# A change to a kernel

A Trainium2 kernel in raw Bass for eight cores. Each change is traced through the code before it is run; then its result is given, and at the end why.

## The inputs

From the reference program:

~~~python
D_MODEL = 1024
BATCH = 4
SEQ = 4096
DEPTH = 1
C_CONV = D_MODEL
CONV_WIDTH = 31
POOL_WINDOWS = (2, 4, 8, 16)
N_POOL_GROUPS = len(POOL_WINDOWS)
C_POOL = D_MODEL
POOL_GROUP = C_POOL // N_POOL_GROUPS
N_BRANCHES = 2
D_FF = 4 * D_MODEL
IN_COLS = 2 * C_CONV + C_POOL + N_BRANCHES * D_MODEL
RMS_EPS = 1e-6
LN_EPS = 1e-5
kernel_name = "hybrid_conv_pool_gated_block"
def setup_inputs(seed: int = 0) -> dict:
    key = jax.random.key(seed)
    ks = jax.random.split(key, 20)
    f32 = jnp.float32
    nrm = lambda k, shape, s: jax.random.normal(k, shape, f32) * s
    return {
        "x": jax.random.normal(ks[0], (BATCH, SEQ, D_MODEL), f32),
        "mix_pre_g": 1.0 + nrm(ks[1], (D_MODEL,), 0.05),
        "w_in": nrm(ks[2], (D_MODEL, IN_COLS), D_MODEL ** -0.5),
        "dw_kernel": nrm(ks[3], (CONV_WIDTH, C_CONV), CONV_WIDTH ** -0.5),
        "dw_bias": nrm(ks[4], (C_CONV,), 0.02),
        "conv_ln_g": 1.0 + nrm(ks[5], (C_CONV,), 0.05),
        "conv_ln_b": nrm(ks[6], (C_CONV,), 0.02),
        "w_conv_out": nrm(ks[7], (C_CONV, D_MODEL), C_CONV ** -0.5),
        "pool_w": nrm(ks[8], (N_POOL_GROUPS, POOL_GROUP, POOL_GROUP), POOL_GROUP ** -0.5),
        "pool_scale": 1.0 + nrm(ks[9], (C_POOL,), 0.1),
        "w_pool_out": nrm(ks[10], (C_POOL, D_MODEL), C_POOL ** -0.5),
        "w_o": nrm(ks[11], (D_MODEL, D_MODEL), D_MODEL ** -0.5),
        "mix_post_g": 1.0 + nrm(ks[12], (D_MODEL,), 0.05),
        "mlp_pre_g": 1.0 + nrm(ks[13], (D_MODEL,), 0.05),
        "w_ff1": nrm(ks[14], (D_MODEL, D_FF), D_MODEL ** -0.5),
        "w_ff2": nrm(ks[15], (D_FF, D_MODEL), D_FF ** -0.5),
        "mlp_post_g": 1.0 + nrm(ks[16], (D_MODEL,), 0.05),
    }
~~~

## The kernel

This version passes the check below.

~~~python
import numpy as np
from contextlib import ExitStack
import concourse.bass as bass
import concourse.mybir as mybir
from concourse.bass_utils import run_bass_kernel_spmd
F32 = mybir.dt.float32
BF16 = mybir.dt.bfloat16
AF = mybir.ActivationFunctionType
ALU = mybir.AluOpType
H = 32
NT = 2048
TT = H + NT
DM = 1024
NCORES = 8
RMS_EPS = 1e-6
LN_EPS = 1e-5
POOL_W = (2, 4, 8, 16)
ZW = NT + 512
OFF_U, U_N = 0, 8 * NT
OFF_Z, Z_N = OFF_U + U_N, 8 * ZW
OFF_R, R_N = OFF_Z + Z_N, 8 * NT
OFF_S, S_N = OFF_R + R_N, 3 * 8192
OFF_C, C_N = OFF_S + S_N, 13824
ARENA_N = OFF_C + C_N
class KB:
    ENG = ("pe", "act", "dve", "pool", "sp")
    N_DMA_SEM = 16
    def __init__(self, nc):
        self.nc = nc
        self.q = {e: [] for e in self.ENG}
        self.count = {e: 0 for e in self.ENG}
        self.last_write = {}
        self.readers = {}
        self.waited = {e: {} for e in self.ENG}
        self.dma_val = [0] * self.N_DMA_SEM
        self.dma_next = 0
        self.n_sw = 0
        self.ranges = {}
        self.over = {}
    def reg(self, name, *pieces):
        self.ranges[name] = pieces
        self.over[name] = []
        for n2, p2 in self.ranges.items():
            if n2 != name and any(a < c + d and c < a + b for a, b in pieces for c, d in p2):
                self.over[name].append(n2)
                self.over[n2].append(name)
    def disjoint(self, names):
        for n in names:
            self.over[n] = [m for m in self.over[n] if m not in names]
    def _need(self, eng, ev, waits):
        sk, v = ev
        if sk == "pe" and eng == "pe":
            return
        if self.waited[eng].get(sk, 0) >= v:
            return
        self.waited[eng][sk] = v
        waits[sk] = max(waits.get(sk, 0), v)
    def _clobbers(self, w):
        return [n for n in self.over.get(w, ()) if n in self.last_write or n in self.readers]
    def op(self, eng, fn, reads=(), writes=(), dma=False, after=()):
        waits = {}
        for ev in after:
            self._need(eng, ev, waits)
        writes = list(writes)
        extra = []
        for w in writes:
            extra.extend(self._clobbers(w))
        for r in reads:
            ev = self.last_write.get(r)
            if ev is not None:
                self._need(eng, ev, waits)
            if isinstance(r, tuple) and r[0] == "ps":
                for ev in self.readers.get(r, ()):
                    if ev[0] != eng:
                        self._need(eng, ev, waits)
        for w in writes + extra:
            ev = self.last_write.get(w)
            if ev is not None:
                self._need(eng, ev, waits)
            for ev in self.readers.get(w, ()):
                self._need(eng, ev, waits)
        if dma and eng == "pool":
            ev = (("w", self.n_sw), 16)
            self.n_sw += 1
        elif dma:
            slot = self.dma_next
            self.dma_next = (self.dma_next + 1) % self.N_DMA_SEM
            if self.dma_val[slot] > 0:
                self._need(eng, (("d", slot), self.dma_val[slot]), waits)
            self.dma_val[slot] += 16
            ev = (("d", slot), self.dma_val[slot])
        else:
            self.count[eng] += 1
            ev = (eng, self.count[eng])
        self.q[eng].append((waits, fn, ev, dma))
        for w in writes:
            self.last_write[w] = ev
            self.readers[w] = []
        for w in extra:
            self.last_write.pop(w, None)
            self.readers.pop(w, None)
        for r in reads:
            self.readers.setdefault(r, []).append(ev)
        return ev
    def final_wait(self, eng, resources):
        waits = {}
        for r in resources:
            ev = self.last_write.get(r)
            if ev is not None:
                self._need(eng, ev, waits)
        self.q[eng].append((waits, None, None, False))
    def emit(self, sems, block):
        deco = {"pe": block.tensor, "act": block.scalar, "dve": block.vector,
                "pool": block.gpsimd, "sp": block.sync}
        needed = {e: set() for e in self.ENG}
        for e in self.ENG:
            for waits, fn, ev, dma in self.q[e]:
                for sk, v in waits.items():
                    if sk in needed:
                        needed[sk].add(v)
        rank = {e: {v: i + 1 for i, v in enumerate(sorted(needed[e]))} for e in self.ENG}
        for e in self.ENG:
            items = self.q[e]
            def body(h, items=items):
                for waits, fn, ev, dma in items:
                    for sk, v in waits.items():
                        h.wait_ge(sems[sk], rank[sk][v] if sk in rank else v)
                    if fn is None:
                        continue
                    inst = fn(h)
                    if dma:
                        inst.then_inc(sems[ev[0]], 16)
                    elif ev[1] in rank[ev[0]]:
                        inst.then_inc(sems[ev[0]], 1)
            deco[e](body)
def build_program():
    nc = bass.Bass("TRN2", target_bir_lowering=False)
    def din(name, shape):
        return nc.dram_tensor(name, shape, F32, kind="ExternalInput").ap()
    xh = din("xh", [TT, DM])
    w_in = din("w_in", [DM, 5120])
    w_conv_out = din("w_conv_out", [DM, DM])
    pool_wt = din("pool_wt", [4, 256, 256])
    w_pool_out = din("w_pool_out", [DM, DM])
    w_o = din("w_o", [DM, DM])
    w_ff1 = din("w_ff1", [DM, 4096])
    w_ff2 = din("w_ff2", [4096, DM])
    vecs = din("vecs", [128, 24])
    gbd = din("gb", [5, DM])
    identd = din("ident", [128, 128])
    pmd = din("pm", [128, 4 * 304])
    convw = din("convw", [8, 128, 16 * 3 * 128])
    out = nc.dram_tensor("out", [NT, DM], F32, kind="ExternalOutput").ap()
    hal = nc.dram_tensor("hal", [2, H, 512], BF16, kind="Internal").ap()
    with ExitStack() as es:
        T = lambda name, shape, dt: es.enter_context(nc.sbuf_tensor(name, shape, dt))
        arena = T("arena", [128, ARENA_N], BF16)
        uth = T("uth", [128, 8, H], BF16)
        xb = T("xb", [128, 3, DM], BF16)
        gb = T("gbt", [128, 2, DM], F32)
        tmpA = T("tmpA", [128, 4, 512], F32)
        sm = T("sm", [128, 48], F32)
        bst = T("bst", [128, 16, 12], F32)
        mv = T("mv", [128, 16, 2], F32)
        rsd = T("rsd", [128, 2, 16], F32)
        epst = T("epst", [128, 2], F32)
        vec = T("vec", [128, 24], F32)
        identb = T("identb", [128, 128], BF16)
        pmb = T("pmb", [128, 4, 304], BF16)
        UH = gb[:, 0, 128:256].bitcast(BF16).rearrange("p (h m g) -> p h m g", h=2, m=2)
        junk = T("junkb", [128, DM], BF16)
        ps = es.enter_context(nc.psum_tensor("ps", [128, 8, 512], F32))
        kb = KB(nc)
        def aview(off, cnt, **dims):
            v = arena[:, off:off + cnt]
            if dims:
                names = list(dims)
                pat = "p (" + " ".join(names) + ") -> p " + " ".join(names)
                v = v.rearrange(pat, **{k: dims[k] for k in names[:-1]})
            return v
        uT = aview(OFF_U, U_N, k=8, t=NT)
        zt = aview(OFF_Z, Z_N, k=8, t=ZW)
        ru = aview(OFF_R, R_N, k=8, t=NT)
        S = [aview(OFF_S + i * 8192, 8192, k=8, n=1024) for i in range(3)]
        wp = aview(OFF_R, 8192, k=8, n=1024)
        ptm = aview(OFF_R + 8192, 8 * 1024, b=8, n=1024)
        pth = aview(OFF_C + 12288, 1024)
        xs = aview(OFF_C, 6 * 2048).bitcast(F32).rearrange("p (b n) -> p b n", b=6)
        UTt = [aview(OFF_C + b * 2304, 2304, g=16, m=144) for b in range(2)]
        Wc = [aview(OFF_C + 4608 + b * 3072, 3072, g=8, d=3, n=128) for b in range(3)]
        wgc = aview(OFF_C, 8192, k=8, n=1024)
        XT_OFF = [OFF_C + 8192, OFF_C + 10240, OFF_S + 4096, OFF_S + 6144]
        xt = [aview(o, 2048).bitcast(F32) for o in XT_OFF]
        t3v = [[aview(XT_OFF[0], 2048, r=16, m=128)], [aview(XT_OFF[1], 2048, r=16, m=128)],
               [xb[:, 0:2, :].rearrange("p b (r m) -> p (b r) m", m=128)],
               [xb[:, 2, :].rearrange("p (r m) -> p r m", m=128), aview(OFF_C + 12288, 1024, r=8, m=128)]]
        hT = aview(OFF_S, 4096, k=8, t=512)
        pwf = arena[:, OFF_Z:OFF_Z + Z_N].bitcast(F32).rearrange("p (k t) -> p k t", k=8)[:, :, 0:256]
        pws = xb[:, 0:2, :].rearrange("p b (k n) -> p (b k) n", k=4)
        def reg_cols(name, off, row, c0, n):
            kb.reg(name, *[(off + k * row + c0, n) for k in range(8)])
        for j in range(16):
            reg_cols(("ut", j), OFF_U, NT, 128 * j, 128)
        kb.reg("uT", (OFF_U, U_N))
        for b in range(4):
            for k in range(8):
                kb.reg(("z", b, k), (OFF_Z + k * ZW + 512 * (b + 1), 512))
                kb.reg(("m1", b, k), (OFF_Z + k * ZW + 512 * b, 512))
        kb.reg("pwf", *[(OFF_Z + k * ZW, 512) for k in range(8)])
        for h in range(4):
            kb.reg(("wp", h), *[(OFF_R + k * 1024 + h * 256, 256) for k in range(8)])
        for c in range(4):
            kb.reg(("pth", c), (OFF_C + 12288 + 256 * c, 256))
        for b in range(8):
            kb.reg(("ptm", b), (OFF_R + 8192 + b * 1024, 1024))
        for h in range(2):
            for r in range(16):
                kb.reg(("utm", h, r), (OFF_R + 4 * h * NT, 4 * NT))
        for cc in range(8):
            kb.reg(("um", cc), (OFF_R + cc * NT, NT))
            for q in range(4):
                kb.reg(("cv", cc, q), (OFF_R + cc * NT, NT))
            kb.reg(("s", cc), (OFF_R + cc * NT, NT))
        for h in range(2):
            kb.reg(("wglu", h), *[(OFF_S + h * 8192 + k * 1024, 512) for k in range(8)])
            kb.reg(("wglu2", h), *[(OFF_S + h * 8192 + k * 1024 + 512, 512) for k in range(8)])
        kb.reg("wgp", (OFF_S, 8192))
        kb.reg("wco", (OFF_S + 8192, 8192))
        kb.reg("wo", (OFF_S + 16384, 8192))
        for k in range(8):
            kb.reg(("w2", k), (OFF_S + 16384 + k * 1024, 1024))
        for b in range(6):
            kb.reg(("xs", b), (OFF_C + b * 2048, 2048))
        for b in range(2):
            kb.reg(("UT", b), (OFF_C + b * 2304, 2304))
            kb.reg(("UTh", b), (OFF_C + b * 2304, 2304))
            kb.disjoint([("UT", b), ("UTh", b)])
        for b in range(3):
            kb.reg(("Wc", b), (OFF_C + 4608 + b * 3072, 3072))
        kb.reg("wgc", (OFF_C, 8192))
        for b in range(4):
            kb.reg(("xt", b), (XT_OFF[b], 2048))
            kb.reg(("hT", b), (OFF_S, 4096))
        kb.disjoint([("hT", b) for b in range(4)])
        kb.reg(("t3", 0, 0), (XT_OFF[0], 2048))
        kb.reg(("t3", 1, 0), (XT_OFF[1], 2048))
        kb.reg(("t3", 3, 1), (OFF_C + 12288, 1024))
        kb.reg(("t3", 2, 0), (ARENA_N, 2048))
        kb.reg(("t3", 3, 0), (ARENA_N + 2048, 1024))
        for b in range(3):
            kb.reg(("xb", b), (ARENA_N + b * 1024, 1024))
        kb.reg(("gb", 0), (ARENA_N + 4096, 2048))
        for h in range(2):
            kb.reg(("UH", h), (ARENA_N + 4096 + 256 + 128 * h, 128))
        for h in range(2):
            for mh in range(2):
                kb.reg(("uhx", h, mh), (ARENA_N + 4096 + 128 * h, 128))
            kb.disjoint([("uhx", h, 0), ("uhx", h, 1)])
        for h in range(2):
            kb.reg(("xth", h), (XT_OFF[1] + h * 1024, 1024))
        kb.disjoint([("utm", h, r) for h in range(2) for r in range(16)])
        kb.disjoint([("cv", cc, q) for cc in range(8) for q in range(4)])
        def ff1_base(c):
            return (OFF_U if c % 2 == 0 else OFF_R) + (c // 2) * 512
        def ff1_view(c):
            return (uT if c % 2 == 0 else ru)[:, :, (c // 2) * 512:(c // 2) * 512 + 512]
        for c in range(8):
            reg_cols(("ff1", c), ff1_base(c), NT, 0, 512)
        FF2_SLOT = {(0, 0): ("z", 4), (0, 1): ("z", 0), (0, 2): ("z", 1), (0, 3): ("z", 2),
                    (1, 0): ("z", 3), (1, 1): ("s", 8192), (1, 2): ("s", 12288), (1, 3): ("s", 20480)}
        def ff2_view(hh, i):
            kind, v = FF2_SLOT[(hh, i)]
            if kind == "z":
                return zt[:, :, v * 512:(v + 1) * 512]
            return aview(OFF_S + v, 4096, f=8, n=512)
        for (hh, i), (kind, v) in FF2_SLOT.items():
            if kind == "z":
                reg_cols(("ff2", hh, i), OFF_Z, ZW, v * 512, 512)
            else:
                kb.reg(("ff2", hh, i), (OFF_S + v, 4096))
        def h1_off(f):
            if f < 16:
                return OFF_C + f * 512
            if f < 24:
                return OFF_S + 4096 + (f - 16) * 512
            return OFF_S + 16384 + (f - 24) * 512
        for f in range(32):
            kb.reg(("h1", f), (h1_off(f), 512))
        def h1v(f):
            return aview(h1_off(f), 512)
        st = {"bank": 0, "k": 0, "alt": 0, "xi": 0, "ti": 0}
        def nb():
            b = st["bank"]
            st["bank"] = (b + 1) % 8
            return b
        def PSK(b):
            return ("ps", b)
        def alt():
            st["alt"] ^= 1
            return "act" if st["alt"] else "dve"
        def nti(n=4):
            st["ti"] = (st["ti"] + 1) % n
            return st["ti"]
        def MM(out_ap, lhsT, rhs, start, stop, reads, writes, skip=False):
            kb.op("pe", lambda e: e.matmul(out_ap, lhsT=lhsT, rhs=rhs, start=start, stop=stop, skip_group_check=skip), reads=reads, writes=writes)
        def TR(out_ap, in_ap, ident_ap, reads, writes):
            kb.op("pe", lambda e: e.transpose(out_ap, in_ap, ident_ap), reads=reads, writes=writes)
        def ACT(out_ap, in_ap, func, reads, writes, bias=None, scale=None, accum=None):
            kw = {}
            if bias is not None:
                kw["bias"] = bias
            if scale is not None:
                kw["scale"] = scale
            if accum is not None:
                kw["accum_out"] = accum
            kb.op("act", lambda e: e.activation(out=out_ap, in_=in_ap, func=func, **kw), reads=reads, writes=writes)
        def TTOP(eng, out_ap, in0, in1, op, reads, writes):
            kb.op(eng, lambda e: e.tensor_tensor(out=out_ap, in0=in0, in1=in1, op=op), reads=reads, writes=writes)
        def TS(eng, out_ap, in0, s1, op0, reads, writes, s2=None, op1=None):
            kw = {} if op1 is None else {"op1": op1}
            kb.op(eng, lambda e: e.tensor_scalar(out=out_ap, in0=in0, scalar1=s1, scalar2=s2, op0=op0, **kw), reads=reads, writes=writes)
        def STT(out_ap, in0, scalar, in1, op0, op1, reads, writes):
            kb.op("dve", lambda e: e.scalar_tensor_tensor(out=out_ap, in0=in0, scalar=scalar, in1=in1, op0=op0, op1=op1),
                  reads=reads, writes=writes)
        def RECIP(out_ap, in_ap, reads, writes):
            kb.op("dve", lambda e: e.reciprocal(out_ap, in_ap), reads=reads, writes=writes)
        def COPY(eng, out_ap, in_ap, reads, writes):
            if eng == "act":
                ACT(out_ap, in_ap, AF.Copy, reads, writes)
            else:
                kb.op(eng, lambda e: e.tensor_copy(out_ap, in_ap), reads=reads, writes=writes)
        def DMA(eng, out_ap, in_ap, reads, writes, after=()):
            return kb.op(eng, lambda e: e.dma_start(out=out_ap, in_=in_ap), reads=reads, writes=writes, dma=True, after=after)
        def DTR(out_ap, in_ap, reads, writes):
            return kb.op("sp", lambda e: e.dma_start(out=out_ap, in_=in_ap, transpose=True), reads=reads, writes=writes, dma=True)
        def wload(sl_ap, src_ap, keys, after=()):
            return DMA("pool", sl_ap, src_ap, [], keys, after=after)
        w_in_v = w_in.rearrange("(k p) n -> p k n", p=128)
        wco_v = w_conv_out.rearrange("(k p) n -> p k n", p=128)
        wpo_v = w_pool_out.rearrange("(k p) n -> p k n", p=128)
        wo_v = w_o.rearrange("(k p) n -> p k n", p=128)
        wff1_v = w_ff1.rearrange("(k p) n -> p k n", p=128)
        wff2_v = w_ff2.rearrange("(f p) n -> p f n", p=128)
        xmain = xh[H:TT, :].rearrange("(j p) n -> j p n", p=128)
        omain = out.rearrange("(j p) n -> j p n", p=128)
        def vcol(base, cc):
            return vec[:, base + cc:base + cc + 1]
        def next_k():
            k = st["k"]
            st["k"] = (k + 1) % 16
            return k
        def rstd_col(P, k):
            ACT(sm[:P, 16 + k:17 + k], sm[:P, k:k + 1], AF.Sqrt, [("sm", k), "eps0"], [("sm", 16 + k)],
                bias=epst[:P, 0:1], scale=1.0 / DM)
            RECIP(sm[:P, 32 + k:33 + k], sm[:P, 16 + k:17 + k], [("sm", 16 + k)], [("sm", 32 + k)])
            return sm[:P, 32 + k:33 + k], ("sm", 32 + k)
        def norm_part(P, src_ap, src_key, gslot):
            k = next_k()
            bi = st["xi"]
            st["xi"] = (bi + 1) % 3
            ACT(junk[:P, :], src_ap, AF.Square, [src_key], ["junkb", ("sm", k)], accum=sm[:P, k:k + 1])
            rs, rsk = rstd_col(P, k)
            STT(xb[:P, bi, :], src_ap, rs, gb[:P, gslot, :], ALU.mult, ALU.mult, [src_key, rsk, ("gb", gslot)], [("xb", bi)])
            return bi
        def transp_part(P, bi, evict):
            b = nb()
            psb = ps[:, b, :].bitcast(BF16)
            for kc in range(8):
                TR(psb[:, kc * 128:kc * 128 + P], xb[:P, bi, kc * 128:(kc + 1) * 128], identb[:P, :P],
                   [("xb", bi), "identb"], [PSK(b)])
            evict(b, psb)
        ORDER = [0, 1, 2, 3, 4, 5, -1] + list(range(6, 16))
        def x_stage(j, after=()):
            b = ORDER.index(j) % 6
            if j < 0:
                return DMA("sp", xs[:H, b, :], xh[0:H, :], [], [("xs", b)], after=after)
            return DMA("sp", xs[:, b, :], xmain[j], [], [("xs", b)], after=after)
        def a_norm(j):
            P = H if j < 0 else 128
            n = ORDER.index(j)
            bis[j] = norm_part(P, xs[:P, n % 6, :], ("xs", n % 6), 0)
            if n + 6 < len(ORDER):
                x_stage(ORDER[n + 6], [wp_ev[3]] if n == 0 else [])
        def a_transp(j, bi):
            if j < 0:
                transp_part(H, bi, lambda b, psb: COPY(
                    "dve", uth[:], psb.rearrange("p (k t) -> p k t", k=8)[:, :, 0:H], [PSK(b)], ["uth"]))
            else:
                transp_part(128, bi, lambda b, psb: COPY(
                    "dve", uT[:, :, 128 * j:128 * j + 128], psb.rearrange("p (k t) -> p k t", k=8), [PSK(b)], [("ut", j)]))
        pbank = {}
        def a_proj(j, c):
            hh = c // 2
            if c % 2 == 0:
                pbank[(j, hh)] = nb()
            b = pbank[(j, hh)]
            for kc in range(8):
                MM(ps[:, b, (c % 2) * 256:(c % 2) * 256 + 256], uT[:, kc, 128 * j:128 * j + 128], wp[:, kc, c * 256:(c + 1) * 256],
                   kc == 0, kc == 7, [("ut", j), ("wp", c)], [PSK(b)])
            if c % 2:
                COPY("act", ptm[:, j % 8, hh * 512:(hh + 1) * 512], ps[:, b, :], [PSK(b)], [("ptm", j % 8)])
        def a_proj_halo():
            b = nb()
            for kc in range(8):
                for c in range(4):
                    MM(ps[32 * c:32 * c + H, b, 0:256], uth[:, kc, :], wp[:, kc, c * 256:(c + 1) * 256], kc == 0, kc == 7,
                       ["uth", ("wp", c)], [PSK(b)], True)
            for c in range(4):
                COPY(alt(), pth[:H, c * 256:(c + 1) * 256], ps[32 * c:32 * c + H, b, 0:256], [PSK(b)], [("pth", c)])
        def a_projh(j, hh):
            b = nb()
            for kc in range(8):
                MM(ps[:, b, :], uT[:, kc, 128 * j:128 * j + 128], wp[:, kc, hh * 512:(hh + 1) * 512], kc == 0, kc == 7,
                   [("ut", j), ("wp", 2 * hh), ("wp", 2 * hh + 1)], [PSK(b)])
            COPY("act", ptm[:, j % 8, hh * 512:(hh + 1) * 512], ps[:, b, :], [PSK(b)], [("ptm", j % 8)])
        def a_pool(t4, cc):
            bz = nb()
            g = cc // 2
            cs = slice(cc * 128, (cc + 1) * 128)
            if t4 == 0:
                MM(ps[:, bz, 0:16], pth[:H, cs], pmb[:H, g, 288:304], True, False, [("pth", g), "pmb"], [PSK(bz)], True)
            else:
                MM(ps[:, bz, 0:16], ptm[:, (4 * t4 - 1) % 8, cs], pmb[:, g, 272:288], True, False, [("ptm", (4 * t4 - 1) % 8), "pmb"], [PSK(bz)], True)
            for i in range(4):
                j = 4 * t4 + i
                a0 = 0 if j == 0 else 144
                n = 128 if i == 3 else 144
                MM(ps[:, bz, i * 128:i * 128 + n], ptm[:, j % 8, cs], pmb[:, g, a0:a0 + n], False, i == 3, [("ptm", j % 8), "pmb"], [PSK(bz)], True)
            COPY(("dve", "act")[cc % 2], zt[:, cc, 512 + 512 * t4:1024 + 512 * t4], ps[:, bz, :], [PSK(bz)], [("z", t4, cc)])
        DMA("act", gb[0:1, 1, :], gbd[0:1, :], [], [("gb", 1)])
        DMA("sp", tmpA[:, 1, 0:128], identd, [], [("tmpA", 1)])
        x_ev = {0: x_stage(0), 1: x_stage(1)}
        wp_ev = [wload(wp[:, :, c * 256:(c + 1) * 256], w_in_v[:, :, 2048 + c * 256:2048 + (c + 1) * 256], [("wp", c)]) for c in range(4)]
        for j, before in ((2, 0), (3, 1), (4, 2), (5, 3)):
            x_ev[j] = x_stage(j, [x_ev[before]])
        DMA("sp", vec[:], vecs, [], ["vec"])
        kb.op("dve", lambda e: e.memset(tmpA[0:1, 0, 0:128], 1.0), writes=[("tmpA", 0)])
        kb.op("dve", lambda e: e.memset(epst[:, 0:1], RMS_EPS), writes=["eps0"])
        kb.op("dve", lambda e: e.memset(epst[:, 1:2], LN_EPS), writes=["eps1"])
        ACT(sm[:, 31:32], epst[:, 0:1], AF.Sqrt, ["eps0"], [("sm", 31)])
        COPY("dve", identb[:], tmpA[:, 1, 0:128], [("tmpA", 1)], ["identb"])
        for hh in range(2):
            MM(ps[:, hh, :], tmpA[0:1, 0, 0:128], gb[0:1, 1, hh * 512:(hh + 1) * 512], True, True, [("tmpA", 0), ("gb", 1)], [PSK(hh)])
            COPY("dve", gb[:, 0, hh * 512:(hh + 1) * 512], ps[:, hh, :], [PSK(hh)], [("gb", 0)])
        st["bank"] = 2
        wload(pmb[:].rearrange("p g n -> p (g n)"), pmd, ["pmb"])
        def glu_load(h):
            wload(S[h][:, :, 0:512], w_in_v[:, :, h * 512:(h + 1) * 512], [("wglu", h)])
            wload(S[h][:, :, 512:1024], w_in_v[:, :, 1024 + h * 512:1024 + (h + 1) * 512], [("wglu2", h)])
        glu_load(0)
        wload(S[2], wpo_v, [("w2", k) for k in range(8)])
        glu_load(1)
        bis = {}
        def a_t(j):
            a_transp(j, bis[j])
        a_norm(0)
        a_t(0)
        a_norm(1)
        a_proj(0, 0)
        a_t(1)
        a_norm(2)
        a_proj(1, 0)
        a_t(2)
        a_norm(3)
        for j in range(2):
            a_proj(j, 1)
        a_projh(2, 0)
        a_t(3)
        a_norm(4)
        a_projh(3, 0)
        for j in range(4):
            a_proj(j, 2)
        a_t(4)
        a_norm(5)
        for j in range(4):
            a_proj(j, 3)
        a_projh(4, 0)
        a_projh(4, 1)
        a_t(5)
        a_norm(-1)
        a_norm(6)
        a_projh(5, 0)
        a_projh(5, 1)
        a_t(-1)
        a_t(6)
        a_norm(7)
        a_proj_halo()
        a_projh(6, 0)
        a_projh(6, 1)
        a_t(7)
        a_norm(8)
        pools = [(t4, cc) for t4 in range(4) for cc in range(8)]
        def some_pools(n):
            for _ in range(n):
                a_pool(*pools.pop(0))
        some_pools(8)
        for j in range(7, 16):
            if j + 2 < 16:
                a_norm(j + 2)
            if j + 1 < 16:
                a_t(j + 1)
            some_pools({8: 2, 9: 2, 10: 2, 11: 2, 12: 2, 13: 2, 14: 2, 15: 2}.get(j, 0))
            a_projh(j, 0)
            a_projh(j, 1)
            if j == 8:
                DMA("sp", pwf, pool_wt.rearrange("g (k p) n -> p (g k) n", p=128), [], ["pwf"])
        ru_cg = ru.rearrange("p c (g x) -> p (c g) x", g=16)
        u_all = [("ut", j) for j in range(16)]
        def glu(h, r):
            ba, bg = nb(), nb()
            for po, col, wk in ((ba, 0, "wglu"), (bg, 512, "wglu2")):
                for kc in range(8):
                    MM(ps[:, po, :], uT[:, kc, :].rearrange("p (m r) -> p r m", r=16)[:, r, :], S[h][:, kc, col:col + 512], kc == 0, kc == 7,
                       (u_all if kc == 0 and r == 0 else []) + ["uT", (wk, h)], [PSK(po)])
            t_i = nti()
            ACT(tmpA[:, t_i, :], ps[:, bg, :], AF.Sigmoid, [PSK(bg)], [("tmpA", t_i)])
            TTOP("dve", ru_cg[:, 64 * h:64 * h + 64, r * 8:r * 8 + 8], ps[:, ba, :].rearrange("p (g c) -> p g c", c=8),
                 tmpA[:, t_i, :].rearrange("p (g c) -> p g c", c=8), ALU.mult, [PSK(ba), ("tmpA", t_i)], [("utm", h, r)])
        uhs = [junk[:64, h * 256:(h + 1) * 256] for h in range(2)]
        uhx = [gb[:, 0, 64 * h:64 * h + 64].bitcast(BF16) for h in range(2)]
        def glu_halo(h):
            b = nb()
            for kc in range(8):
                for i in range(4):
                    MM(ps[32 * i:32 * i + H, b, 0:256], uth[:, kc, :], S[h][:, kc, 256 * i:256 * i + 256], kc == 0, kc == 7,
                       ["uth", ("wglu" if i < 2 else "wglu2", h)], [PSK(b)], True)
            t_i = nti()
            ACT(tmpA[:64, t_i, 0:256], ps[64:128, b, 0:256], AF.Sigmoid, [PSK(b)], [("tmpA", t_i)])
            TTOP("dve", uhs[h], ps[:64, b, 0:256], tmpA[:64, t_i, 0:256], ALU.mult, [PSK(b), ("tmpA", t_i)], [("uhs", h)] + (["junkb"] if h == 0 else []))
            for q in range(2):
                DMA("sp", hal[h][:, 256 * q:256 * q + 256], uhs[h][32 * q:32 * q + 32, :], [("uhs", h)], [("hal", h, q)])
            for mh in range(2):
                DMA("sp", uhx[h][mh * 64:(mh + 1) * 64, :].rearrange("g (r c) -> g r c", r=16),
                    hal[h][mh * 16:(mh + 1) * 16, :].rearrange("r (g c) -> g r c", c=8), [("hal", h, 0), ("hal", h, 1)], [("uhx", h, mh)])
        def halo_t(h):
            b = nb()
            psb = ps[:, b, :].bitcast(BF16)
            TR(psb[:, 0:128], uhx[h][:], identb[:], [("uhx", h, 0), ("uhx", h, 1), "identb"], [PSK(b)])
            COPY("dve", UH[:, h, :, :].rearrange("p m g -> p (m g)"), psb[:, 0:128], [PSK(b)], [("UH", h)])
        def fold_scale():
            for q in range(8):
                TS("dve", pws[:, q, :], pwf[:, q, :], vcol(16, q), ALU.mult, ["pwf", "vec"], [("xb", q // 4)])
        def fold(g):
            for i in range(2):
                for hh in range(2):
                    b = nb()
                    for dk in range(2):
                        MM(ps[:, b, :], pws[:, 2 * g + dk, i * 128:(i + 1) * 128], S[2][:, 2 * g + dk, hh * 512:(hh + 1) * 512],
                           dk == 0, dk == 1, [("xb", g // 2), ("w2", 2 * g + dk)], [PSK(b)])
                    fold_ev.append((b, 2 * g + i, hh))
            while fold_ev:
                b, row, hh = fold_ev.pop(0)
                COPY(alt(), S[2][:, row, hh * 512:(hh + 1) * 512], ps[:, b, :], [PSK(b)], [("w2", row)])
        fold_ev = []
        def wc_load(w):
            wload(Wc[w % 3].rearrange("p g d n -> p (g d n)"), convw[w // 2][:, (w % 2) * 3072:(w % 2 + 1) * 3072], [("Wc", w % 3)])
        def cv_t2(cc):
            bf, h = cc % 2, cc // 4
            DTR(UTt[bf][:, :, 16:144], ru[:, cc, :], [("utm", h, r) for r in range(16)] + [("um", cc)], [("UT", bf)])
            COPY("dve", UTt[bf][:, :, 14:16], UH[:, h, :, 16 * (cc % 4):16 * (cc % 4) + 16].rearrange("p m g -> p g m"),
                 [("UH", h)], [("UTh", bf)])
        def cv_mm(cc, q):
            bf = cc % 2
            w = cc * 2 + q // 2
            b = nb()
            for g4 in range(4):
                gl = q * 4 + g4
                for d in range(3):
                    MM(ps[:, b, g4 * 128:(g4 + 1) * 128], UTt[bf][:, gl, 14 + d:142 + d], Wc[w % 3][:, gl % 8, d, :], d == 0, d == 2,
                       [("UT", bf), ("UTh", bf), ("Wc", w % 3)], [PSK(b)])
            dst = ru[:, cc, :].rearrange("p (r g c) -> p g r c", r=16, g=16)[:, q * 4:q * 4 + 4, :, :]
            bia = gb[:, 1, cc * 128 + q * 32:cc * 128 + q * 32 + 32].rearrange("p (g o c) -> p g o c", g=4, o=1).to_broadcast([128, 4, 16, 8])
            TTOP("dve", dst, ps[:, b, :].rearrange("p (g r c) -> p g r c", g=4, r=16), bia, ALU.add,
                 [PSK(b), ("gb", 1)], [("cv", cc, q)])
            if q % 2 == 1 and w + 3 < 16:
                wc_load(w + 3)
        def ln_stat(h, r):
            kb.op("dve", lambda e: e.bn_stats(out=bst[:, r, 6 * h:6 * h + 6], in_=ru[:, 4 * h:4 * h + 4, r * 128:(r + 1) * 128]),
                  reads=[("cv", cc, q) for cc in range(4 * h, 4 * h + 4) for q in range(4)], writes=[("bst", h, r)])
        def ln_aggr(r):
            kb.op("dve", lambda e: e.bn_aggr(out=mv[:, r, :], in_=bst[:, r, :]), reads=[("bst", 0, r), ("bst", 1, r)], writes=[("mv", r)])
        def ln_rstd():
            ACT(rsd[:, 0, :], mv[:, :, 1:2].rearrange("p r o -> p (r o)"), AF.Sqrt, [("mv", r) for r in range(16)] + ["eps1"], ["sd"],
                bias=epst[:, 1:2], scale=1.0)
            RECIP(rsd[:, 1, :], rsd[:, 0, :], ["sd"], ["rsd"])
        def ln_apply(r):
            v = ru[:, :, r * 128:(r + 1) * 128]
            TS("dve", v, v, mv[:, r, 0:1], ALU.subtract, [("mv", r), "rsd"] + [("cv", cc, q) for cc in range(8) for q in range(4)],
               [("nr", r)], s2=rsd[:, 1, r:r + 1], op1=ALU.mult)
        def cv_t3(cc):
            i = cc % 4
            for h in range(2 if i == 3 else 1):
                n = 8 if i == 3 else 16
                DTR(t3v[i][h], ru[:, cc, h * n * 128:(h + 1) * n * 128], [("nr", r) for r in range(16)], [("t3", i, h)])
        def cv_silu(cc):
            i = cc % 4
            sv = ru[:, cc, :].rearrange("p (m r) -> p m r", r=16)
            for h, t in enumerate(t3v[i]):
                n = 16 // len(t3v[i])
                ACT(sv[:, :, h * n:(h + 1) * n], t.rearrange("p r m -> p m r"), AF.Silu,
                    [("t3", i, k) for k in range(len(t3v[i]))] + ["vec"], [("s", cc)], bias=vcol(8, cc), scale=vcol(0, cc))
        def gate_pool(blk, cc):
            by, bg = nb(), nb()
            for kc in range(8):
                MM(ps[:, by, :], S[2][:, kc, cc * 128:(cc + 1) * 128], zt[:, kc, 512 + blk * 512:1024 + blk * 512], kc == 0, kc == 7,
                   [("z", blk, kc), ("w2", kc)], [PSK(by)])
            for kc in range(8):
                MM(ps[:, bg, :], S[0][:, kc, cc * 128:(cc + 1) * 128], uT[:, kc, blk * 512:(blk + 1) * 512], kc == 0, kc == 7,
                   ["uT", "wgp"], [PSK(bg)])
            t_i = nti()
            ACT(tmpA[:, t_i, :], ps[:, bg, :], AF.Sigmoid, [PSK(bg)], [("tmpA", t_i)])
            TTOP("dve", zt[:, cc, blk * 512:(blk + 1) * 512], ps[:, by, :], tmpA[:, t_i, :], ALU.mult,
                 [PSK(by), ("tmpA", t_i)], [("m1", blk, cc)])
        def gate_conv_g(blk, cc):
            bg = nb()
            for kc in range(8):
                MM(ps[:, bg, :], wgc[:, kc, cc * 128:(cc + 1) * 128], uT[:, kc, blk * 512:(blk + 1) * 512], kc == 0, kc == 7,
                   ["uT", "wgc"], [PSK(bg)])
            t_i = nti(4 if blk == 0 else 2)
            ACT(tmpA[:, t_i, :], ps[:, bg, :], AF.Sigmoid, [PSK(bg)], [("tmpA", t_i)])
            return t_i
        def gate_conv_y(blk, cc, t_i):
            by = nb()
            for kc in range(8):
                MM(ps[:, by, :], S[1][:, kc, cc * 128:(cc + 1) * 128], ru[:, kc, blk * 512:(blk + 1) * 512], kc == 0, kc == 7,
                   [("s", kc), "wco"], [PSK(by)])
            m1 = zt[:, cc, blk * 512:(blk + 1) * 512]
            TTOP("dve", tmpA[:, t_i, :], ps[:, by, :], tmpA[:, t_i, :], ALU.mult, [PSK(by), ("tmpA", t_i)], [("tmpA", t_i)])
            TTOP("dve", m1, tmpA[:, t_i, :], m1, ALU.add, [("tmpA", t_i), ("m1", blk, cc)], [("m1", blk, cc)])
        gate_ahead = []
        def gate_conv(blk, cc):
            if blk == 0:
                if cc == 0:
                    gate_ahead.extend(gate_conv_g(0, c) for c in range(3))
                elif cc < 6:
                    gate_ahead.append(gate_conv_g(0, cc + 2))
                gate_conv_y(0, cc, gate_ahead.pop(0))
            else:
                gate_conv_y(blk, cc, gate_conv_g(blk, cc))
        DMA("sp", gb[:, 1, :], gbd[4:5, :].partition_broadcast(128), [], [("gb", 1)])
        for w in range(3):
            wc_load(w)
        for r in range(16):
            glu(0, r)
            if r in (0, 1):
                some_pools(4)
            if r == 2:
                glu_halo(0)
            if r == 6:
                fold_scale()
            if r in (9, 11, 13, 15):
                fold((r - 9) // 2)
        wload(S[0][:, :, :], w_in_v[:, :, 4096:5120], ["wgp"])
        def interleave(main, side, lead=0):
            n, m = len(main), len(side)
            done = 0
            for i, f in enumerate(main):
                f()
                want = 0 if i < lead else (i - lead + 1) * m // (n - lead)
                while done < want:
                    side[done]()
                    done += 1
        def conv_pieces(ccs):
            ccs = list(ccs)
            out_p = [lambda c=ccs[0]: cv_t2(c)]
            for i, c in enumerate(ccs):
                if i + 1 < len(ccs):
                    out_p.append(lambda c=ccs[i + 1]: cv_t2(c))
                for q in range(4):
                    out_p.append(lambda c=c, q=q: cv_mm(c, q))
            return out_p
        halo_t(0)
        main = [lambda r=r: glu(1, r) for r in range(16)]
        main.insert(1, lambda: glu_halo(1))
        side0 = conv_pieces(range(4))
        side0.pop(0)()
        side0.pop(0)()
        interleave(main, side0, 3)
        halo_t(1)
        groups = [lambda b=b, c=c: gate_pool(b, c) for b in range(4) for c in range(8)]
        side1 = conv_pieces(range(4, 8))
        for n, r in enumerate(range(16)):
            side1.insert(2 * n + 3, lambda r=r: ln_stat(0, r))
        side1.pop(0)()
        side1.pop(0)()
        interleave(groups[:12], side1, 3)
        wload(S[1][:, :, :], wco_v, ["wco"], after=[kb.last_write[("Wc", 0)]])
        wload(wgc, w_in_v[:, :, 3072:4096], ["wgc"])
        def ln_a(rs):
            for r in rs:
                ln_stat(1, r)
                ln_aggr(r)
        def ln_b(rs):
            for r in rs:
                ln_apply(r)
        side2 = [lambda q=q: ln_a(range(4 * q, 4 * q + 4)) for q in range(4)] + [ln_rstd] + \
                [lambda q=q: ln_b(range(4 * q, 4 * q + 4)) for q in range(4)]
        interleave(groups[12:20], side2)
        def t3_pair(i):
            cv_t3(2 * i)
            cv_t3(2 * i + 1)
        def silu_pair(i):
            cv_silu(2 * i)
            cv_silu(2 * i + 1)
        DMA("sp", gb[:, 1, :], gbd[1:2, :].partition_broadcast(128), [], [("gb", 1)])
        DMA("sp", gb[:, 0, :], gbd[2:3, :].partition_broadcast(128), [], [("gb", 0)])
        t3_pair(0)
        t3_pair(1)
        for n in range(20, 32):
            groups[n]()
            if n in (23, 26, 29, 31):
                i = (n - 22) // 3
                silu_pair(i)
                if i < 2:
                    t3_pair(i + 2)
        wload(S[2][:, :, :], wo_v, ["wo"])
        def ff1_load(c):
            wload(ff1_view(c), wff1_v[:, :, c * 512:(c + 1) * 512], [("ff1", c)])
        def ff2_load(hh, i):
            wload(ff2_view(hh, i), wff2_v[:, 8 * i:8 * i + 8, hh * 512:(hh + 1) * 512], [("ff2", hh, i)])
        ff2_load(0, 0)
        def resid_a(b2, tb):
            k, k2 = next_k(), next_k()
            tt = tmpA[:, 2 * tb:2 * tb + 2, :].rearrange("p a n -> p (a n)")
            kk = [("tmpA", 2 * tb), ("tmpA", 2 * tb + 1)]
            def tt_half(hh):
                TTOP("dve", tt[:, hh * 512:(hh + 1) * 512], ps[:, b2[hh], :], gb[:, 1, hh * 512:(hh + 1) * 512], ALU.mult,
                     [PSK(b2[hh]), ("gb", 1)], [("tmpA", 2 * tb + hh)])
            tt_half(0)
            ACT(junk[:, 0:512], ps[:, b2[0], :], AF.Square, [PSK(b2[0])], ["junkb", ("sm", k)], accum=sm[:, k:k + 1])
            ACT(junk[:, 512:1024], ps[:, b2[1], :], AF.Square, [PSK(b2[1])], ["junkb", ("sm", k2)], accum=sm[:, k2:k2 + 1])
            TTOP("dve", sm[:, k:k + 1], sm[:, k:k + 1], sm[:, k2:k2 + 1], ALU.add, [("sm", k), ("sm", k2)], [("sm", k)])
            tt_half(1)
            ACT(sm[:, 16 + k:17 + k], sm[:, k:k + 1], AF.Sqrt, [("sm", k), "eps0"], [("sm", 16 + k)],
                bias=epst[:, 0:1], scale=1.0 / DM)
            return (k, tt, kk)
        def resid_b(ctx, res_ap, res_key, j):
            k, tt, kk = ctx
            RECIP(sm[:, 32 + k:33 + k], sm[:, 16 + k:17 + k], [("sm", 16 + k)], [("sm", 32 + k)])
            STT(res_ap, tt, sm[:, 32 + k:33 + k], res_ap, ALU.mult, ALU.add, kk + [("sm", 32 + k), res_key], [res_key])
            DMA("sp", omain[j], res_ap, [res_key], [("outh", j)])
        def e_load(j):
            DMA("sp", xt[j % 4], xmain[j], [], [("xt", j % 4)])
        def h_transp(j, bi):
            tl = j % 4
            DTR(hT[:, :, tl * 128:(tl + 1) * 128], xb[:, bi, :], [("xb", bi)], [("hT", tl)])
        e_pend = []
        def e_norm(j):
            e_pend.append((j, norm_part(128, xt[j % 4], ("xt", j % 4), 0)))
        def e_tile(j):
            if 1 <= j <= 4:
                e_norm(j - 1)
            if j + 2 < 16:
                e_load(j + 2)
            b2 = (nb(), nb())
            for hh in range(2):
                for kc in range(8):
                    MM(ps[:, b2[hh], :], zt[:, kc, j * 128:(j + 1) * 128], S[2][:, kc, hh * 512:(hh + 1) * 512], kc == 0, kc == 7,
                       [("m1", j // 4, kc), "wo"], [PSK(b2[hh])])
            if e_pend and e_pend[0][0] <= j - 2:
                h_transp(*e_pend.pop(0))
            ctx = resid_a(b2, 1)
            resid_b(ctx, xt[j % 4], ("xt", j % 4), j)
        e_load(0)
        e_load(1)
        FF2_ORDER = [(0, 1), (0, 2), (0, 3), (1, 0)]
        for blk in range(4):
            main = [lambda c=c: gate_conv(blk, c) for c in range(8)]
            side = [lambda i=i: e_tile(4 * (blk - 1) + i) for i in range(4)] if blk else []
            interleave(main, side)
            if blk:
                ff2_load(*FF2_ORDER[blk - 1])
            ff1_load(2 * blk)
            ff1_load(2 * blk + 1)
        ff2_load(1, 1)
        ff2_load(1, 2)
        def s6_load(j):
            DMA("sp", xt[0], omain[j], [("outh", j)], [("xt", 0)])
        def s6_norm():
            return norm_part(128, xt[0], ("xt", 0), 0)
        def ff1_unit(fc):
            b = nb()
            c, fl = fc // 4, fc % 4
            wv = ff1_view(c)
            for kc in range(8):
                MM(ps[:, b, :], wv[:, kc, fl * 128:(fl + 1) * 128], hT[:, kc, :], kc == 0, kc == 7,
                   [("ff1", c)] + [("hT", t) for t in range(4)], [PSK(b)])
            t_i = nti(2)
            ACT(tmpA[:, t_i, :], ps[:, b, :], AF.Relu, [PSK(b)], [("tmpA", t_i)])
            TTOP("dve", h1v(fc), tmpA[:, t_i, :], tmpA[:, t_i, :], ALU.mult, [("tmpA", t_i)], [("h1", fc)])
        def last_tile(b2):
            parts = [(0, 512, b2[0], 0), (512, 256, b2[1], 0), (768, 256, nb(), 0)]
            tt = tmpA[:, 2:4, :].rearrange("p a n -> p (a n)")
            ks = []
            for c0, n, b, o in parts:
                hh, w0 = c0 // 512, c0 % 512
                for fc in range(32):
                    MM(ps[:, b, 0:n], h1v(fc)[:, 384:512], ff2_view(hh, fc // 8)[:, fc % 8, w0:w0 + n],
                       fc == 0, fc == 31, [("h1", fc), ("ff2", hh, fc // 8)], [PSK(b)])
                k = next_k()
                ks.append(k)
                ACT(junk[:, c0:c0 + n], ps[:, b, 0:n], AF.Square, [PSK(b)], ["junkb", ("sm", k)], accum=sm[:, k:k + 1])
                if len(ks) > 1:
                    TTOP("dve", sm[:, k:k + 1], sm[:, ks[-2]:ks[-2] + 1], sm[:, k:k + 1], ALU.add, [("sm", k), ("sm", ks[-2])], [("sm", k)])
                TTOP("dve", tt[:, c0:c0 + n], ps[:, b, 0:n], gb[:, 1, c0:c0 + n], ALU.mult, [PSK(b), ("gb", 1)], [("tmpA", 2 + hh)])
            k = ks[-1]
            ACT(sm[:, 16 + k:17 + k], sm[:, k:k + 1], AF.Sqrt, [("sm", k), "eps0"], [("sm", 16 + k)], bias=epst[:, 0:1], scale=1.0 / DM)
            RECIP(sm[:, 32 + k:33 + k], sm[:, 16 + k:17 + k], [("sm", 16 + k)], [("sm", 32 + k)])
            for h, eng in enumerate(("sp", "act")):
                c = slice(h * 512, (h + 1) * 512)
                STT(xt[1][:, c], tt[:, c], sm[:, 32 + k:33 + k], xt[1][:, c], ALU.mult, ALU.add,
                    [("tmpA", 2 + h), ("sm", 32 + k), ("xth", h)], [("xth", h)])
                DMA(eng, omain[15][:, c], xt[1][:, c], [("xth", h)], [("outl", h)])
        for blk in range(4):
            main = [lambda f=f: ff1_unit(f) for f in range(32)]
            if blk == 0:
                interleave(main[:12], [lambda i=i: e_tile(12 + i) for i in range(4)])
                ff2_load(1, 0)
                ff2_load(1, 3)
                DMA("sp", gb[:, 1, :], gbd[3:4, :].partition_broadcast(128), [], [("gb", 1)])
                main = main[12:]
            for f in main[:-6]:
                f()
            if blk < 3:
                s6_load(4 * blk + 4)
                bi = s6_norm()
            for f in main[-6:]:
                f()
            for tl in range(4):
                j = 4 * blk + tl
                last = j == 15
                DMA("sp", xt[1], omain[j], [("outh", j)], [("xth", 0), ("xth", 1)] if last else [("xt", 1)])
                b2 = (nb(), nb())
                if last:
                    last_tile(b2)
                    continue
                for hh in range(2):
                    x = 2 * tl + hh
                    if blk < 3 and x < 4:
                        if x < 3:
                            s6_load(4 * blk + 5 + x)
                        h_transp(4 * blk + 4 + x, bi)
                        if x < 3:
                            bi = s6_norm()
                    for fc in range(32):
                        MM(ps[:, b2[hh], :], h1v(fc)[:, tl * 128:(tl + 1) * 128], ff2_view(hh, fc // 8)[:, fc % 8, :],
                           fc == 0, fc == 31, [("h1", fc), ("ff2", hh, fc // 8)], [PSK(b2[hh])])
                if not last:
                    ctx = resid_a(b2, 1)
                    resid_b(ctx, xt[1], ("xt", 1), j)
        kb.final_wait("sp", [("outh", j) for j in range(16)] + [("outl", h) for h in range(2)])
        sems = {}
        for e in ("pe", "act", "dve", "pool"):
            sems[e] = es.enter_context(nc.semaphore("s_" + e))
        for i in range(KB.N_DMA_SEM):
            sems[("d", i)] = es.enter_context(nc.semaphore("s_d%d" % i))
        for i in range(kb.n_sw):
            sems[("w", i)] = es.enter_context(nc.semaphore("s_w%d" % i))
        block = es.enter_context(nc.Block())
        kb.emit(sems, block)
    return nc
def _pool_mats(first):
    pm = np.zeros((128, 4, 304), np.float32)
    t = np.arange(128)
    for g, w in enumerate(POOL_W):
        d = t[None, :] - t[:, None]
        band = ((d >= 0) & (d < w)).astype(np.float32)
        std = band / w - np.eye(128, dtype=np.float32)
        cnt = np.minimum(t + 1, w).astype(np.float32)
        fst = band / cnt[None, :] - np.eye(128, dtype=np.float32)
        tp = np.arange(128)[:, None]
        tt = np.arange(16)[None, :]
        prev = ((tt + 128 - tp) < w).astype(np.float32) / w
        pm[:, g, 0:128] = (fst if first else std)
        pm[:, g, 128:144] = prev
        pm[:, g, 144:272] = std
        pm[:, g, 272:288] = prev
        pm[0:32, g, 288:304] = prev[96:128, :]
    return pm.reshape(128, 4 * 304)
def _conv_mats(dw_kernel):
    k = np.asarray(dw_kernel, np.float32)
    W = np.zeros((8, 16, 8, 16, 3, 16, 8), np.float32)
    kk = k.reshape(31, 8, 16, 8)
    for d in range(3):
        for r in range(16):
            for rp in range(16):
                j = 16 * (d - 2) + r - rp + 30
                if 0 <= j <= 30:
                    for c in range(8):
                        W[:, r, c, :, d, rp, c] = kk[j, :, :, c]
    return W.reshape(8, 128, 16 * 3 * 128)
def _prep_inputs(inp):
    f = lambda a: np.ascontiguousarray(np.asarray(a, dtype=np.float32))
    x = f(inp["x"])
    cm = lambda v: f(v).reshape(8, 128).T
    vecs = np.zeros((128, 24), np.float32)
    vecs[:, 0:8] = cm(inp["conv_ln_g"])
    vecs[:, 8:16] = cm(inp["conv_ln_b"])
    vecs[:, 16:24] = cm(inp["pool_scale"])
    gbm = np.stack([f(inp["mix_pre_g"]), f(inp["mix_post_g"]), f(inp["mlp_pre_g"]), f(inp["mlp_post_g"]), f(inp["dw_bias"])])
    shared = {k: f(inp[k]) for k in ("w_in", "w_conv_out", "w_pool_out", "w_o", "w_ff1", "w_ff2")}
    shared["pool_wt"] = f(np.transpose(f(inp["pool_w"]), (0, 2, 1)))
    shared["vecs"] = vecs
    shared["gb"] = gbm
    shared["ident"] = np.eye(128, dtype=np.float32)
    shared["convw"] = _conv_mats(inp["dw_kernel"])
    maps = []
    for c in range(NCORES):
        b, half = divmod(c, 2)
        xh = np.zeros((TT, DM), np.float32)
        if half == 1:
            xh[:, :] = x[b, NT - H:2 * NT, :]
        else:
            xh[H:, :] = x[b, 0:NT, :]
        m = dict(shared)
        m["xh"] = xh
        m["pm"] = _pool_mats(first=(half == 0))
        maps.append(m)
    return maps
def kernel(**inputs):
    maps = _prep_inputs(inputs)
    nc = build_program()
    res = run_bass_kernel_spmd(nc, maps, core_ids=list(range(NCORES)))
    outs = [np.asarray(r["out"], dtype=np.float32) for r in res.results]
    y = np.stack(outs).reshape(4, 2 * NT, DM)
    return y
~~~

## The check

Each version is built for the chip and then run in the instruction-level simulator with its race detector on. The run must end, and the outputs must be finite and agree with the reference within bounds. A version can fail by a data race, a semaphore race, a deadlock, NaN or inf, wrong values, a read of memory that it has not written, or a refusal by the build. The simulator fills memory that was never written with NaN and refuses most reads of bytes that still belong to an earlier tile.

## Change 1, to the kernel above

~~~diff
--- before.py
+++ after.py
@@ -553,10 +553,11 @@
                 COPY(alt(), S[2][:, row, hh * 512:(hh + 1) * 512], ps[:, b, :], [PSK(b)], [("w2", row)])
         fold_ev = []
         def wc_load(w):
-            wload(Wc[w % 3].rearrange("p g d n -> p (g d n)"), convw[w // 2][:, (w % 2) * 3072:(w % 2 + 1) * 3072], [("Wc", w % 3)])
+            kb.op("pool", lambda e: e.dma_start(out=Wc[w % 3].rearrange("p g d n -> p (g d n)"), in_=convw[w // 2][:, (w % 2) * 3072:(w % 2 + 1) * 3072],
+                                                max_dma_last_dim=1024), writes=[("Wc", w % 3)], dma=True)
         def cv_t2(cc):
             bf, h = cc % 2, cc // 4
-            DTR(UTt[bf][:, :, 16:144], ru[:, cc, :], [("utm", h, r) for r in range(16)] + [("um", cc)], [("UT", bf)])
+            DTR(UTt[bf][:, :, 16:144], ru[:, cc, :], ([("utm", h, r) for r in range(16)] if cc % 4 == 0 else []) + [("um", cc)], [("UT", bf)])
             COPY("dve", UTt[bf][:, :, 14:16], UH[:, h, :, 16 * (cc % 4):16 * (cc % 4) + 16].rearrange("p m g -> p g m"),
                  [("UH", h)], [("UTh", bf)])
         def cv_mm(cc, q):
@@ -594,10 +595,9 @@
                 DTR(t3v[i][h], ru[:, cc, h * n * 128:(h + 1) * n * 128], [("nr", r) for r in range(16)], [("t3", i, h)])
         def cv_silu(cc):
             i = cc % 4
-            sv = ru[:, cc, :].rearrange("p (m r) -> p m r", r=16)
             for h, t in enumerate(t3v[i]):
-                n = 16 // len(t3v[i])
-                ACT(sv[:, :, h * n:(h + 1) * n], t.rearrange("p r m -> p m r"), AF.Silu,
+                n = 2048 // len(t3v[i])
+                ACT(ru[:, cc, h * n:(h + 1) * n], t.rearrange("p r m -> p (r m)"), AF.Silu,
                     [("t3", i, k) for k in range(len(t3v[i]))] + ["vec"], [("s", cc)], bias=vcol(8, cc), scale=vcol(0, cc))
         def gate_pool(blk, cc):
             by, bg = nb(), nb()
@@ -622,10 +622,11 @@
         def gate_conv_y(blk, cc, t_i):
             by = nb()
             for kc in range(8):
-                MM(ps[:, by, :], S[1][:, kc, cc * 128:(cc + 1) * 128], ru[:, kc, blk * 512:(blk + 1) * 512], kc == 0, kc == 7,
+                MM(ps[:, by, :], S[1][:, kc, cc * 128:(cc + 1) * 128], ru[:, kc, :].rearrange("p (r m) -> p r m", r=16)[:, :, 32 * blk:32 * blk + 32], kc == 0, kc == 7,
                    [("s", kc), "wco"], [PSK(by)])
             m1 = zt[:, cc, blk * 512:(blk + 1) * 512]
-            TTOP("dve", tmpA[:, t_i, :], ps[:, by, :], tmpA[:, t_i, :], ALU.mult, [PSK(by), ("tmpA", t_i)], [("tmpA", t_i)])
+            tv = tmpA[:, t_i, :].rearrange("p (m r) -> p r m", r=16)
+            TTOP("dve", tv, ps[:, by, :].rearrange("p (r m) -> p r m", r=16), tv, ALU.mult, [PSK(by), ("tmpA", t_i)], [("tmpA", t_i)])
             TTOP("dve", m1, tmpA[:, t_i, :], m1, ALU.add, [("tmpA", t_i), ("m1", blk, cc)], [("m1", blk, cc)])
         gate_ahead = []
         def gate_conv(blk, cc):
@@ -650,7 +651,6 @@
                 fold_scale()
             if r in (9, 11, 13, 15):
                 fold((r - 9) // 2)
-        wload(S[0][:, :, :], w_in_v[:, :, 4096:5120], ["wgp"])
         def interleave(main, side, lead=0):
             n, m = len(main), len(side)
             done = 0
@@ -675,6 +675,7 @@
         side0 = conv_pieces(range(4))
         side0.pop(0)()
         side0.pop(0)()
+        wload(S[0][:, :, :], w_in_v[:, :, 4096:5120], ["wgp"], after=[kb.last_write[("UT", 1)]])
         interleave(main, side0, 3)
         halo_t(1)
         groups = [lambda b=b, c=c: gate_pool(b, c) for b in range(4) for c in range(8)]
~~~

### Trace

1. The hunks in order.
   - `wc_load`: the convolution weight DMA into `Wc[w % 3]` is written out through `kb.op` with `max_dma_last_dim=1024`.
   - `cv_t2`: the `("utm", h, r)` reads stay only for `cc % 4 == 0`; `("um", cc)` stays.
   - `cv_silu`: `ru[:, cc, :]` is written contiguously as `(r m)` instead of scattered as `(m r)`.
   - `gate_conv_y`: the moving operand becomes a strided `(r, m)` slice of `ru[:, kc, :]`, and the multiply uses rearranged views of PSUM and `tmpA`.
   - The `wgp` load into `S[0]` moves to after two `cv_t2` pieces and gets an `after` event.

2. `wc_load`. `w` is the function's parameter, so each lambda holds its own value. The write key is still `("Wc", w % 3)`, with `dma=True` on `pool`, so the event is a fresh `("w", n)` semaphore of 16 as `wload` gave. The fp32 to BF16 cast stays on GpSimd, where the Trainium skill places casting DMAs. The row is 3072 elements, three runs of 1024. Whether the builder takes the keyword is not printed, so nothing rests on it.

3. `cv_t2`. Could the transpose for `cc = 1` read `ru` before the GLU wrote it? `cv_t2(0)` is issued first on `sp` and reads all sixteen `("utm", 0, r)`, so `sp` waits there for the largest `dve` count among them. Later `sp` instructions stand behind that wait. For `cc = 4` the same happens with `h = 1`, and `conv_pieces(range(4, 8))` puts `cv_t2(4)` first.
   Could the add into `("cv", 1, q)` overwrite `ru[:, 1, :]` while that transpose still reads it? `("um", 1)` has the same range as `("cv", 1, q)`, so `_clobbers` returns it, and its reader, the DTR event, is waited on. A middle trip, `cc = 6`, is held by `("um", 6)` likewise. Both directions are covered.

4. The moved `wgp` load. `kb.last_write[("UT", 1)]` must exist: the two `side0.pop(0)()` calls just above issue `cv_t2(0)` and `cv_t2(1)`, the second writing `("UT", 1)`. Readers of `S[0]` as `wglu` and `wglu2` for `h = 0`, `glu_halo(0)` included, were issued earlier and are found through `over["wgp"]`. The GLU for `h = 1` uses `S[1]`. Could the `pool` queue lock up? The DTR for `cc = 1` waits on `glu(0, r)` results and earlier users of the `UT` bytes, none of which needs a `pool` instruction standing behind `wgp`. `wc_load(3)` queues behind it, which costs only time. `gate_pool` reads `"wgp"` by name and waits for the load.

5. `cv_silu` layout. For `i < 3`, `t` is `[128, 16, 128]`, flattened to 2048, written at `ru[:, cc, 0:2048]`. For `i = 3` there are two pieces of `[128, 8, 128]`, written at 0..1024 and 1024..2048, giving r = 0..7 and 8..15. Element (r, m) lands at column `128 r + m`. The in-place overwrite of `ru[:, cc, :]` is held because the ACT reads every `("t3", i, k)`, whose DTRs read the old contents. Writes and sizes agree.

6. `gate_conv_y` arithmetic. Time is `t = 16 m + r`. For block 0 the slice is m = 0..31 for all 16 values of r, 512 columns; for block 3 it is m = 96..127. PSUM holds order `(r, m)` with m of 32. `tv` addresses `tmpA` column `16 m + r` as (r, m), matching the sigmoid, which was computed from `uT` in time order. The second add uses `tmpA` in time order with `m1`. The PSUM operand is the only one from PSUM, `tv` is fp32 in SBUF, and 512 fp32 columns fill one bank. Numerically the permutation is consistent, provided `ru` keeps its contents for all four blocks.

7. Does `ru` keep its contents? The block loop ends each trip with `ff1_load(2 * blk)` and `ff1_load(2 * blk + 1)`. For odd `c`, `ff1_view(c)` is `ru[:, :, (c // 2) * 512:(c // 2) * 512 + 512]`.
   - After block 0, `ff1_load(1)` writes `ru[:, :, 0:512]`.
   - Before the change, block 0 alone used those columns (time 0..511), so they were dead.
   - After it, columns 0..511 hold r = 0, 1, 2, 3 for all m = 0..127. Block 1 reads m = 32..63 at columns 32..63, 160..191, 288..319 and 416..447 of them, for each `kc`. Blocks 2 and 3 read there as well.
   - After block 1, `ff1_load(3)` writes columns 512..1023, still needed by blocks 2 and 3. After block 2, `ff1_load(5)` takes 1024..1535, needed by block 3. `ff1_load(7)` comes after block 3 and harms nothing.

8. Does any wait order the two? `ff1_load(1)` writes `("ff1", 1)`. Its `over` list holds `("s", kc)`, so the DMA waits on the PE readers of block 0. Then `op` runs `self.last_write.pop(w, None)` and pops the readers of `("s", kc)`. Block 1's matmul reads `("s", kc)`, finds no `last_write`, and takes no wait on the DMA. PE first waits on the `("ff1", 1)` event in `ff1_unit(4)`, after all `gate_conv` blocks. The DMA in turn does not wait for block 1's reads, which are recorded later. So the DMA write on the `pool` queue and block 1's PE reads of the same SBUF bytes are unordered. The coarse `("s", kc)` names hid nothing while the columns were disjoint; now they are not.

9. The even chunk, for contrast: `ff1_load(0)` writes `uT[:, :, 0:512]`, and `gate_conv_g` for block 1 reads columns 512..1023. That side stays in time order and remains safe.

10. Weighing. Steps 2 to 6 leave no fault apart from the keyword and the three-dimensional moving operand, whose builder handling is not printed. Steps 7 and 8 give a fault present on every schedule: an unordered DMA write and PE read of `ru` columns 0..511 from block 1 on. The same bytes would also give wrong values once the weights land, but the race detector meets the unordered pair during the run, before any output is compared. The forecast is a data race.

Verdict before the run: it fails with a data race (chance of passing: 3 in 100).

### Result

The version failed with a data race.

~~~text
RaceCondition: Single-core race (core 0)
WRITE(arena) without proper synchronization with prior op READ(arena) which is PE instruction #2277, but this WRITE is only synchronized with PE instructions through #2268. The current op is SDMA packets on SWDGE queue 0 (qPoolDynamic) engines 0,1,2,3,4,5,6,7,8,9,10,11,12,13,14,15 (#32 on engine 0).
Prior Instruction I-2649 :  PE Matmult out=[dt.float32@ps_set+512:[[4096, 128], [1, 512]]] in=[dt.bfloat16@arena_set+36896:[[91648, 128], [128, 16], [1, 32]], dt.bfloat16@arena_set+61440:[[91648, 128], [1, 128]]] start_tensor_calc=True stop_tensor_calc=False tile_size=(128, 128) tile_position=(0, 0) 
Current Instruction I-8737 :  PL DMACopy out=[dt.bfloat16@arena_set+36864:[[91648, 128], [2048, 8], [1, 512]]] in=[dt.float32@w_ff1_set+512:[[4096, 128], [524288, 8], [1, 512]]] queue=qPoolDynamic mode=Copy oob_is_err=True cce_op=AluOpType.bypass single_packet=False ant_dge_precooked=False  update:S[s_w32]+=16
  Fil
~~~

## Trying a fix

Steps 7 and 8 found this fault. The write at 36864 from `w_ff1_set+512` is `ff1_load(1)`; the read at 36896 is block 1's `m = 32`, `kc = 0`. PE #2268 ends block 0's reads, eight `gate_conv_g` matmuls follow, then #2277. All four odd loads must wait for block 3.

~~~diff
--- before.py
+++ after.py
@@ -773,5 +773,6 @@
                 ff2_load(*FF2_ORDER[blk - 1])
             ff1_load(2 * blk)
-            ff1_load(2 * blk + 1)
+        for c in range(1, 8, 2):
+            ff1_load(c)
         ff2_load(1, 1)
         ff2_load(1, 2)
~~~

With no odd load inside the loop, `("s", kc)` keeps the readers of all four blocks. `ff1_load(1)` then waits for block 3's last reads, and the other odd loads stand behind that wait on `pool`. The even loads remain safe in time order. The loads wait only for earlier work, and SBUF use and semaphore count are unchanged. The remaining risk is wrong values from the new permutation, which step 6 finds consistent. A pass is likely. Chance of passing: 93 in 100.

The patched version passed the check.

The patched version passed, so the unordered pair is gone and the outputs agree with the reference; it was not run on a chip. The patch cures the fault and keeps every part of the change. It gives up the overlap of `ff1_load(1)`, `ff1_load(3)` and `ff1_load(5)` with later blocks; each needs that wait in this layout, and `ff1_load(7)` already came after block 3.

## Why change 1 failed

The rule is in the code: `op` makes a writer wait only for readers recorded before it, and a read looks in `last_write` only under its own name, where `("s", kc)` never holds the load's event. In the original kernel block 0 alone read columns 0 to 511 of `ru`, so no later block read the columns that the load overwrote. A chip would be harmed: the code lets the weights replace activations still to be multiplied, and the Trainium skill calls unsynchronized concurrent access a real hazard. That harm is not run.

The trace in hindsight. Steps 7 and 8 decided it, and both hold: the column ranges for block 1 recount correctly, and the wait that covers only reads recorded before it is the missing order. Two doubts in step 10 rested on unprinted builder behaviour. Both are settled: the program built and ran with the keyword, and the message prints the moving operand as `[128, 16], [1, 32]`; the patched version keeps both. The later overlaps in step 7, from `ff1_load(3)` and `ff1_load(5)`, follow from the same arithmetic but no message names them. The patched version removes them too.

To carry over. When a change reorders a buffer's columns, recompute which columns each later block reads, and compare them with every load that reuses part of that buffer between blocks. In a tracker like this one, a write that pops a coarse name leaves later reads under that name without a wait.
